# A change to a kernel

A Trainium2 kernel in raw Bass for eight cores. Each change is traced through the code before it is run; then its result is given, and at the end why.

## The inputs

From the reference program:

~~~python
D_MODEL = 1024
BATCH = 4
SEQ = 4096
DEPTH = 1
MEM_LEN = 256
POOL_WINDOWS = (2, 4, 8, 16)
POOL_GROUPS = 4
POOL_GROUP_DIM = D_MODEL // 8
POOL_WIDTH = POOL_GROUPS * POOL_GROUP_DIM
RET_HEADS = 4
RET_QK_DIM = D_MODEL // 8
RET_V_DIM = D_MODEL // 4
RET_QK_WIDTH = RET_HEADS * RET_QK_DIM
RET_V_WIDTH = RET_HEADS * RET_V_DIM
RET_CHUNK = 128
ROPE_BASE = 10000.0
XA_HEADS = 4
XA_HEAD_DIM = D_MODEL // 8
XA_WIDTH = XA_HEADS * XA_HEAD_DIM
N_BRANCHES = 3
IN_WIDTHS = (POOL_WIDTH, RET_QK_WIDTH, RET_QK_WIDTH, RET_V_WIDTH, RET_V_WIDTH, XA_WIDTH, N_BRANCHES * D_MODEL)
N_GROUPS = 4
EXPERTS_PER_GROUP = 8
TOP_K = 2
D_EXPERT = D_MODEL // 4
LN_EPS = 1e-5
ALPHA = (2.0 * DEPTH) ** 0.25
BETA = (8.0 * DEPTH) ** -0.25
kernel_name = 'hybrid_pool_retention_memory_hmoe'
~~~

The reference program's inputs, by name, type and shape, before any split over the cores:

~~~text
x: float32 [4, 4096, 1024]
mem: float32 [4, 256, 1024]
positions: int32 [4, 4096]
w_in: float32 [1, 1024, 7168]
w_pool_grp: float32 [1, 4, 128, 128]
pool_scale: float32 [1, 512]
ret_gn_w: float32 [1, 4, 256]
w_mem_kv: float32 [1, 1024, 1024]
w_br_pool: float32 [1, 512, 1024]
w_br_ret: float32 [1, 1024, 1024]
w_br_xa: float32 [1, 512, 1024]
w_out: float32 [1, 1024, 1024]
ln1_w: float32 [1, 1024]
ln1_b: float32 [1, 1024]
w_grp_router: float32 [1, 1024, 4]
b_grp_router: float32 [1, 4]
w_exp_router: float32 [1, 1024, 32]
b_exp_router: float32 [1, 32]
w_exp_gate: float32 [1, 4, 8, 1024, 256]
w_exp_up: float32 [1, 4, 8, 1024, 256]
w_exp_down: float32 [1, 4, 8, 256, 1024]
ln2_w: float32 [1, 1024]
ln2_b: float32 [1, 1024]
~~~

## The kernel

This version passes the check below. Parts that the changes do not touch are left out, as marked.

~~~python
from contextlib import ExitStack
import numpy as np
import concourse.bass as bass
import concourse.mybir as mybir
from concourse.bass_utils import run_bass_kernel_spmd
F32 = mybir.dt.float32
BF16 = mybir.dt.bfloat16
I32 = mybir.dt.int32
ALU = mybir.AluOpType
AF = mybir.ActivationFunctionType
AX = mybir.AxisListType
D = 1024
SEQ = 4096
T = 2048
NT = 16
# ... lines 16 to 22 left out
NSLOT = 6
# ... lines 24 to 29 left out
COL_POOL, COL_Q, COL_K, COL_V, COL_G, COL_XQ, COL_GATE = 0, 512, 1024, 1536, 2560, 3584, 4096
EARLY = ("wk", "wv0", "wv1", "wq", "wg0", "wg1", "gt1a", "gt1b", "wbr0", "wbr1", "wxq", "wmk", "wmv", "wpool", "gt0a", "gt0b", "gt2a",
         "gt2b", "wbp", "wbx", "wo0", "wo1")
def build_program():
# ... lines 34 to 44 left out
    pool_scale = din("pool_scale", [128, 4])
# ... lines 46 to 55 left out
    c_misc = din("c_misc", [128, 96])
# ... lines 57 to 60 left out
    wb_gu = nc.dram_tensor("wb_gu", [NEXP * 128, 4096], BF16, kind="Internal").ap()
    wb_d = nc.dram_tensor("wb_d", [NEXP * 128, 2048], BF16, kind="Internal").ap()
    c_ident = din("c_ident", [128, 128])
    c_invf = din("c_invf", [128, 64])
    c_mask = din("c_mask", [128, 128])
    c_ret = din("c_ret", [128, 76])
    c_invcnt = din("c_invcnt", [128, 4, 16])
    y_out = nc.dram_tensor("y_out", [T, D], F32, kind="ExternalOutput").ap()
    with ExitStack() as es:
# ... lines 70 to 74 left out
        M = sb("M", [128, 8, T], BF16)
        ACC = sb("ACC", [128, NT, D], F32)
        ring = [sb(f"ring{i}", [128, 4096], BF16) for i in range(NSLOT)]
        UN = sb("UN", [128, 3072], F32)
        lnw = sb("lnw", [128, D], F32)
        lnb = sb("lnb", [128, D], F32)
        identb = sb("identb", [128, 128], BF16)
        invf = sb("invf", [128, 64], F32)
        cret = sb("cret", [128, 76], F32)
        invcnt = sb("invcnt", [128, 4, 16], F32)
        pscale = sb("pscale", [128, 4], F32)
# ... lines 86 to 97 left out
        cmisc = sb("cmisc", [128, 96], F32)
# ... lines 99 to 107 left out
        pcol1 = cmisc[:, 13:14]
        jrow = cmisc[:, 16:16 + NDYN]
        e256 = cmisc[:, 32:64]
        dbase = cmisc[:, 64:96]
        h4 = lambda ap: ap.rearrange("p (h c) -> p h c", h=4)
        kdp = cret[:, 0:64]
        kdec = cret[:, 64:68]
        eps2 = cret[:, 68:72]
        mhalf = cret[:, 72:76]
        mask = small[:, 128:256]
        S = h4(lnw[:])
        S_bf = [h4(lnb[:, i * 512:(i + 1) * 512].bitcast(BF16)) for i in range(2)]
# ... lines 120 to 125 left out
        Mb = M[:].rearrange("p k t -> p (k t)")
# ... lines 127 to 136 left out
        PB = [es.enter_context(nc.psum_tensor(f"pb{i}", [128, 1024], F32)) for i in range(4)]
        def bank(i):
            return PB[i // 2][:, (i % 2) * 512:(i % 2) * 512 + 512]
        def bank_bf(i):
            return bank(i).bitcast(BF16)
        xT = A[:]
        SC0 = 32768
        Z = acc_bf16(0, 8 * T).rearrange("p (k t) -> p k t", k=8)
        XP = acc_bf16(SC0, NT * D).rearrange("p (t d) -> p t d", t=NT)
        place_ap = [r[:] for r in ring] + [acc_bf16(SC0 + i * 8192, 4096) for i in range(4)]
        tab_own = UN[:].rearrange("p (t c) -> p t c", t=NT)
        tab_prev = m_f32(0, NT * 192).rearrange("p (t c) -> p t c", t=NT)
# ... lines 149 to 157 stand in the diff
                       "wo0": 0, "wo1": 3}
        exp_place = [4, 5, 1, 2, 0, 3]
        units = []
# ... lines 161 to 191 left out
        def w8(name):
            return place(name).rearrange("p (k n) -> p k n", k=8)
# ... lines 194 to 199 left out
        done_with = {"wk": (s_kq, NT), "wv0": (s_v, NT), "wv1": (s_v, NT), "wq": (s_kq, NT), "wg0": (s_g, NT), "wg1": (s_g, NT),
                     "gt1a": (s_gt1, 16), "gt1b": (s_gt1, 32), "wbr0": (s_br1, 16), "wbr1": (s_br1, 32), "wpool": (s_u, 16),
                     "gt0a": (s_gt02, 32), "gt0b": (s_gt02, 64), "gt2a": (s_gt02, 32), "gt2b": (s_gt02, 64),
                     "wbp": (s_br02, 64), "wbx": (s_br02, 64), "wmk": (s_km, 4), "wmv": (s_vm, 2), "wxq": (s_xq, 16),
# ... lines 204 to 210 left out
        s_id, s_ct, s_pos, s_con, s_gnw = sem("ident"), sem("iota_utri"), sem("pos"), sem("consts"), sem("gnw")
# ... lines 212 to 214 left out
        s_tabd, s_tab, s_ini = sem("tabd"), sem("tab"), sem("ini")
        s_t12, s_t34, s_sub, s_kr, s_kd = sem("t12"), sem("t34"), sem("ksub"), sem("krot"), sem("kd")
        s_gp = sem("gsum")
        s_qkr, s_tp, s_qkT, s_sc, s_smk, s_vd = sem("qkrot"), sem("tp"), sem("qkT"), sem("sc"), sem("smk"), sem("vd")
        s_kv, s_S, s_Sbf, s_y, s_yt = sem("kv"), sem("S"), sem("Sbf"), sem("y"), sem("yt")
        s_sg, s_sgw, s_Z = sem("sg"), sem("sgw"), sem("Z")
        s_nm, s_rstd, s_yn, s_yret = sem("normsteps"), sem("rstd"), sem("yn"), sem("yret")
        s_sig1, s_mm1, s_sig, s_mm, s_Ma, s_M = sem("sig1"), sem("mm1"), sem("sig"), sem("mm"), sem("Ma"), sem("M")
        s_ub, s_tail, s_ps, s_step, s_grp, s_yp, s_pool = sem("ub"), sem("tail"), sem("pooled"), sem("pstep"), sem("grp"), sem("yp"), sem("pool")
        s_mem, s_KmT, s_Vm, s_xqT, s_se, s_mx, s_ex = sem("mem"), sem("KmT"), sem("Vm"), sem("xqT"), sem("scores"), sem("max"), sem("exp_")
# ... lines 225 to 235 left out
        s_st = [sem(f"st{i}") for i in range(4)]
        def sp_consts(e):
# ... lines 238 to 244 stand in the diff
        def act_table(e, which):
            e.wait_ge(s_tabd, 5 * which + 5)
            e.activation(out=tabs[1 - which][:, :, 0:128], in_=tmpA, func=AF.Sin, scale=float(-2.0 * np.pi)).then_inc(s_tab, 1)
            e.wait_ge(s_tab, 2 * which + 1)
            e.copy(out=tabs[1 - which][:, :, 128:192], in_=tabs[1 - which][:, :, 0:64]).then_inc(s_tab, 1)
        def dve_table(e, which, part):
            if part == 0:
                e.tensor_tensor(out=tmpA[:, :, 0:64], in0=posf[:, 1 - which, :].unsqueeze(2).broadcast_to([128, NT, 64]),
                                in1=invf[:].unsqueeze(1).broadcast_to([128, NT, 64]), op=ALU.mult).then_inc(s_tabd, 1)
# ... lines 254 to 261 left out
            else:
                e.scalar_tensor_tensor(out=tmpA, in0=tmpA, scalar=0.5, in1=tmpA, op0=ALU.is_gt, op1=ALU.subtract).then_inc(s_tabd, 1)
# ... lines 264 to 270 stand in the diff
            e.tensor_copy(out=wr_hif, in_=wr_hi[:]).then_inc(s_ini, 1)
            e.wait_ge(s_ini, 3)
            e.tensor_tensor(out=wr_lo[:], in0=wr32, in1=wr_hif, op=ALU.subtract).then_inc(s_ini, 1)
# ... lines 274 to 293 left out
        def pe_prev_k(e, t):
# ... lines 295 to 299 left out
            wv = w8("wk")
            for k in range(8):
                ins = e.matmul(bank(t % 2), lhsT=Z[:, k, t * 128:(t + 1) * 128], rhs=wv[:, k, :], start=(k == 0), stop=(k == 7))
            ins.then_inc(s_k, 1)
        def pe_prev_G(e, t):
            e.wait_ge(s_kd, t + 1)
            for c in range(4):
                ins = e.matmul(bank(2 + c), lhsT=XP[:, t, c * 128:(c + 1) * 128], rhs=kd[:, t, :], start=(t == 0), stop=(t == NT - 1))
            if t == NT - 1:
                ins.then_inc(s_gp, 1)
        def pe_prev(e):
# ... lines 311 to 321 left out
            for c in range(4, 8):
                for t in range(NT):
                    ins = e.matmul(bank(G_bank[c]), lhsT=XP[:, t, c * 128:(c + 1) * 128], rhs=kd[:, t, :], start=(t == 0), stop=(t == NT - 1))
                ins.then_inc(s_gp, 1)
        def pe_prev_S(e):
# ... lines 327 to 330 left out
            for h in range(4):
                wv = w8(("wv0", "wv1")[h // 2])
                for k in range(8):
                    ins = e.matmul(bank(2 + h)[:, 0:256], lhsT=G(k)[:, h * 128:(h + 1) * 128], rhs=wv[:, k, (h % 2) * 256:(h % 2) * 256 + 256],
                                   start=(k == 0), stop=(k == 7))
            ins.then_inc(s_S0, 1)
        def act_xp(e, t):
            e.wait_ge(s_xtp, t + 1)
            if t == NT - 1:
                e.copy(out=xTh[:], in_=tr_bank(t)[:, :, 112:128])
            e.copy(out=Z[:, :, t * 128:(t + 1) * 128], in_=tr_bank(t)).then_inc(s_xT, 1)
# ... lines 342 to 346 left out
            ins.then_inc(s_kd, 1)
        def act_prev(e):
# ... lines 349 to 355 stand in the diff
                    act_xp(e, t + 2)
                if t == 10:
                    act_table(e, 1)
            for c in (0, 2, 4, 6):
                e.wait_ge(s_gp, max(1, c - 2))
                if c == 4:
                    e.wait_ge(s_k, NT)
# ... lines 363 to 368 stand in the diff
        def dve_prev_rot(e, t):
            src = h4(bank(t % 2))
# ... lines 371 to 378 left out
            e.tensor_tensor(out=t12, in0=src, in1=cs1, op=ALU.mult).then_inc(s_t12, 1)
            e.tensor_tensor(out=pt34, in0=src, in1=cs2, op=ALU.mult).then_inc(s_t34, 1)
            e.wait_ge(s_t12, t + 1)
            e.tensor_tensor(out=t12[:, :, 0:64], in0=t12[:, :, 0:64], in1=t12[:, :, 64:128], op=ALU.subtract).then_inc(s_sub, 1)
            e.wait_ge(s_t34, t + 1)
# ... lines 384 to 400 stand in the diff
                e.tensor_copy(out=G(c), in_=bank(G_bank[c])).then_inc(s_kr, 1)
        h8 = lambda ap: ap.rearrange("p (h c) -> p h c", h=8)
        t12 = h8(m_f32(0, 1024))
        t34 = h8(m_f32(4096, 1024))
        qk = h8(m_bf16(8192, 1024))
        vd = [h4(m_bf16(10240 + i * 2048, 1024)) for i in range(2)]
# ... lines 407 to 417 left out
        kqps, yps, vps = PB[0], h4(PB[1][:]), h4(PB[2][:])
        tp6 = bank_bf(6).rearrange("p (k c) -> p k c", k=8)
        yt7 = bank_bf(7).rearrange("p (k c) -> p k c", k=8)
        sc7 = h4(bank(7))
# ... lines 422 to 425 left out
        def pe_two(e, t, pr, names, ready):
            for hf in range(2):
                if ready:
                    e.wait_ge(*landed(names[hf]))
                wv = w8(names[hf])
# ... lines 431 to 438 left out
        def pe_tp(e, t):
            e.wait_ge(s_qkr, t + 1)
            for h in range(8):
                ins = e.transpose(out=tp6[:, h, :], in_=qk[:, h, :], identity=identb[:])
            ins.then_inc(s_tp, 1)
        def pe_yT(e, t):
            e.wait_ge(s_yret, t + 1)
            for k in range(8):
                ins = e.transpose(out=yt7[:, k, :], in_=yret[:, k * 128:(k + 1) * 128], identity=identb[:])
            ins.then_inc(s_yt, 1)
        def pe_own(e):
# ... lines 450 to 453 left out
            e.wait_ge(s_S, 1)
            pe_two(e, 0, 2, ("wv0", "wv1"), False).then_inc(s_v, 1)
            pe_tp(e, 0)
            for t in range(NT):
                e.wait_ge(s_vd, t + 1)
                for h in range(4):
                    ins = e.matmul(vps[:, h, :], lhsT=qk[:, 4 + h, :], rhs=vd[t % 2][:, h, :], start=True, stop=True)
                ins.then_inc(s_kv, 1)
                if t + 1 < NT:
                    if t > 0:
                        e.wait_ge(s_sg, t)
                    pe_kq(e, t + 1)
                e.wait_ge(s_qkT, t + 1)
                if t >= 2:
                    e.wait_ge(s_Z, t - 1)
# ... lines 469 to 471 left out
                if t + 1 < NT:
                    e.wait_ge(s_S, t + 2)
                    pe_two(e, t + 1, 2, ("wv0", "wv1"), False).then_inc(s_v, 1)
                    e.wait_ge(s_t34, NT + t + 2)
                else:
                    e.wait_ge(s_sg, t)
                pe_two(e, t, 0, ("wg0", "wg1"), t == 0).then_inc(s_g, 1)
                e.wait_ge(s_smk, t + 1)
                e.wait_ge(s_Sbf, t + 1)
                if t > 0:
                    e.wait_ge(s_yn, t)
                for h in range(4):
                    e.matmul(yps[:, h, :], lhsT=smk[:, h, :], rhs=vd[t % 2][:, h, :], start=True, stop=False)
                    ins = e.matmul(yps[:, h, :], lhsT=qkT[:, h, :], rhs=S_bf[t % 2][:, h, :], start=False, stop=True)
                ins.then_inc(s_y, 1)
                if t + 1 < NT:
# ... lines 488 to 495 stand in the diff
                e.wait_ge(s_y, t - 1)
            for h in range(4):
                ins = e.activation(out=vd[t % 2][:, h, :], in_=vps[:, h, :], func=AF.Identity, scale=kdec[:, h:h + 1])
            ins.then_inc(s_vd, 1)
        def act_yn(e, t):
# ... lines 501 to 505 left out
            ins.then_inc(s_yn, 1)
        def act_Z(e, t):
            e.wait_ge(s_yt, t + 1)
            e.copy(out=Z[:, :, t * 128:(t + 1) * 128], in_=yt7).then_inc(s_Z, 1)
        def act_own(e):
            act_S0(e)
            act_vd(e, 0)
            for t in range(NT):
# ... lines 514 to 516 left out
                e.copy(out=qkT, in_=tp6).then_inc(s_qkT, 1)
                if t >= 2:
                    act_Z(e, t - 2)
# ... lines 520 to 523 left out
                e.wait_ge(s_g, t + 1)
                if t > 0:
                    e.wait_ge(s_sgw, t)
# ... lines 527 to 533 stand in the diff
            cs2 = tab_own[:, t, 0:128].unsqueeze(1).broadcast_to([128, 8, 128])
            n = NT + t + 1
            e.wait_ge(s_kq, t + 1)
# ... lines 537 to 540 left out
            e.tensor_tensor(out=t12, in0=src, in1=cs1, op=ALU.mult).then_inc(s_t12, 1)
            e.tensor_tensor(out=t34, in0=src, in1=cs2, op=ALU.mult).then_inc(s_t34, 1)
            e.wait_ge(s_t12, n)
            if t > 0:
                e.wait_ge(s_tp, t)
                e.wait_ge(s_kv, t)
            e.tensor_tensor(out=qk[:, :, 0:64], in0=t12[:, :, 0:64], in1=t12[:, :, 64:128], op=ALU.subtract)
            e.wait_ge(s_t34, n)
            e.tensor_tensor(out=qk[:, :, 64:128], in0=t34[:, :, 0:64], in1=t34[:, :, 64:128], op=ALU.add).then_inc(s_qkr, 1)
        def dve_norm(e, t):
# ... lines 551 to 553 left out
            ins.then_inc(s_nm, 1)
            e.wait_ge(s_nm, 4 * t + 1)
            for h in range(4):
# ... lines 557 to 563 stand in the diff
            e.scalar_tensor_tensor(out=nm, in0=mv[:, :, 0], scalar=-1.0, in1=rstd, op0=ALU.mult, op1=ALU.mult).then_inc(s_nm, 1)
        def pool_rstd(e, t):
            e.wait_ge(s_nm, 4 * t + 3)
            if t > 0:
                e.wait_ge(s_yn, t)
            e.tensor_tensor(out=rstd, in0=ve, in1=mhalf, op=ALU.pow).then_inc(s_rstd, 1)
        def dve_yret(e, t):
            e.wait_ge(s_yn, t + 1)
            e.wait_ge(s_sgw, t + 1)
            if t > 0:
                e.wait_ge(s_yt, t)
            e.tensor_tensor(out=yret, in0=yn, in1=sgw, op=ALU.mult).then_inc(s_yret, 1)
        def dve_own(e):
            e.wait_ge(s_tab, 4)
            e.wait_ge(s_gp, 5)
            dve_rot(e, 0)
            for t in range(NT):
                if t > 0:
                    dve_norm(e, t - 1)
                e.wait_ge(s_kv, t + 1)
                e.wait_ge(s_S, t + 1)
                e.wait_ge(s_Sbf, t + 1)
                if t + 1 < NT:
# ... lines 587 to 592 stand in the diff
                    e.wait_ge(s_y, t)
                e.tensor_tensor(out=smk, in0=sc7, in1=mask.unsqueeze(1).broadcast_to([128, 4, 128]), op=ALU.mult).then_inc(s_smk, 1)
# ... lines 595 to 600 stand in the diff
            if t >= 2:
                e.wait_ge(s_y, t - 1)
            for h in range(4):
                ins = e.tensor_scalar(out=S_bf[t % 2][:, h, :], in0=S[:, h, :], scalar1=GAMC[h], scalar2=None, op0=ALU.mult)
            ins.then_inc(s_Sbf, 1)
        def pool_sgw(e, t):
            e.wait_ge(s_sg, t + 1)
# ... lines 608 to 611 left out
            for i in range(2):
                ins = e.tensor_tensor(out=sgw[:, i * 512:(i + 1) * 512], in0=sg[:, i * 512:(i + 1) * 512], in1=gnw[i], op=ALU.mult)
            ins.then_inc(s_sgw, 1)
        memT = UN[:, 0:1024].bitcast(BF16).rearrange("p (k m) -> p k m", k=8)
        KmT = UN[:, 1024:1536].bitcast(BF16).rearrange("p (h m) -> p h m", h=4)
# ... lines 617 to 626 stand in the diff
                    e.wait_ge(*landed(gn))
                    e.wait_ge(*landed(bn))
                if it >= 2:
                    e.wait_ge(s_sig1, it - 1)
                for k in range(8):
                    ins = e.matmul(bank(b), lhsT=w8(gn)[:, k, jc], rhs=xT[:, k, cols], start=(k == 0), stop=(k == 7))
                ins.then_inc(s_gt1, 1)
                if it >= 2:
                    e.wait_ge(s_mm1, it - 1)
                for k in range(8):
                    ins = e.matmul(bank(2 + b), lhsT=w8(bn)[:, k, jc], rhs=Z[:, k, cols], start=(k == 0), stop=(k == 7))
                ins.then_inc(s_br1, 1)
        def act_merge1(e):
            e.wait_ge(s_qkr, NT)
            for it in range(32):
# ... lines 642 to 652 stand in the diff
        XA0 = SC0 + 16384
        YX, YP = Z[:, 0:4, :], Z[:, 4:8, :]
        xqT = [h4(t_[:].bitcast(BF16)) for t_ in (lnw, lnb)]
        P = h4(acc_f32(XA0, 1024))
        Pn = acc_bf16(XA0 + 4096, 1024)
        pT = acc_bf16(XA0 + 6144, 1024).rearrange("p (q s) -> p q s", q=8)
# ... lines 659 to 663 left out
        rs = [small[:, 64 + i * 4:68 + i * 4] for i in range(2)]
        scps = h4(PB[1][:])
        pt4 = bank_bf(4).rearrange("p (q s) -> p q s", q=8)
        pv5 = h4(bank(5))
        def pe_mem(e):
            e.wait_ge(s_mem, 16)
            e.wait_ge(*landed("wmk"))
            for h in range(4):
                for k in range(8):
                    ins = e.matmul(bank(4 + h)[:, 0:256], lhsT=w8("wmk")[:, k, h * 128:(h + 1) * 128], rhs=memT[:, k, :], start=(k == 0), stop=(k == 7))
                ins.then_inc(s_km, 1)
            e.wait_ge(*landed("wmv"))
            for c in range(2):
                e.wait_ge(s_KmT, c + 1)
                for k in range(8):
                    ins = e.matmul(bank(4 + c), lhsT=memT[:, k, c * 128:(c + 1) * 128], rhs=w8("wmv")[:, k, :], start=(k == 0), stop=(k == 7))
                ins.then_inc(s_vm, 1)
        def act_mem(e):
            for h in range(4):
                e.wait_ge(s_km, h + 1)
                e.copy(out=KmT[:, h, :], in_=bank(4 + h)[:, 0:256]).then_inc(s_KmT, 1)
            for c in range(2):
                e.wait_ge(s_vm, c + 1)
                e.copy(out=Vm[:, c, :], in_=bank(4 + c)).then_inc(s_Vm, 1)
        def pe_xq(e, n):
            g, h = n // 4, n % 4
            if n == 0:
                e.wait_ge(*landed("wxq"))
                e.wait_ge(s_sig1, 32)
            if n >= 2:
                e.wait_ge(s_xqT, n - 1)
            for k in range(8):
                ins = e.matmul(bank(n % 2), lhsT=w8("wxq")[:, k, h * 128:(h + 1) * 128], rhs=xT[:, k, g * 512:(g + 1) * 512],
                               start=(k == 0), stop=(k == 7))
            ins.then_inc(s_xq, 1)
        def pe_sc(e, i):
            if i % 4 == 0:
                e.wait_ge(s_xqT, i + 4)
            if i == 0:
                e.wait_ge(s_KmT, 4)
                e.wait_ge(s_mm1, 32)
            else:
                e.wait_ge(s_ex, i)
            for h in range(4):
                ins = e.matmul(scps[:, h, :], lhsT=xqT[i // 4 % 2][:, h, (i % 4) * 128:(i % 4) * 128 + 128], rhs=KmT[:, h, :], start=True, stop=True)
            ins.then_inc(s_se, 1)
        def pe_pt(e, i):
            e.wait_ge(s_pn, i + 1)
            if i == 0:
                e.wait_ge(s_Vm, 2)
            else:
                e.wait_ge(s_pT, i)
            for q in range(8):
                ins = e.transpose(out=pt4[:, q, :], in_=Pn[:, q * 128:(q + 1) * 128], identity=identb[:])
            ins.then_inc(s_pt, 1)
        def pe_pv(e, i):
# ... lines 720 to 722 left out
            for h in range(4):
                for c in range(2):
                    ins = e.matmul(pv5[:, h, :], lhsT=Vm[:, c, h * 128:(h + 1) * 128], rhs=pT[:, 2 * h + c, :], start=(c == 0), stop=(c == 1))
            ins.then_inc(s_pv, 1)
        def pe_pool(e, i):
            gi, g = i // NG, i % NG
            wpv = w8("wpool")
            if i == 0:
                e.wait_ge(*landed("wpool"))
                e.wait_ge(s_KmT, 4)
            else:
                e.wait_ge(s_ub, i)
            if g == 0:
                if i >= 2:
                    e.wait_ge(s_yp, i - 1)
                for k in range(8):
                    ins = e.matmul(bank(7)[:, 0:16], lhsT=wpv[:, k, gi * 128:(gi + 1) * 128], rhs=xTh[:, k, :], start=(k == 0), stop=(k == 7))
            for k in range(8):
                ins = e.matmul(bank(6), lhsT=wpv[:, k, gi * 128:(gi + 1) * 128], rhs=xT[:, k, g * 512:(g + 1) * 512],
                               start=(k == 0), stop=(k == 7))
            ins.then_inc(s_u, 1)
        def pe_grp(e, i):
# ... lines 745 to 749 left out
            e.matmul(bank(7), lhsT=wgrp_b[:, i // NG, :], rhs=pooled, start=True, stop=True).then_inc(s_grp, 1)
# ... lines 751 to 765 left out
        def act_xq(e, n):
# ... lines 767 to 770 left out
            e.activation(out=xqT[g % 2][:, h, :], in_=bank(n % 2), func=AF.Copy, scale=XSC).then_inc(s_xqT, 1)
# ... lines 772 to 778 left out
        def act_pool(e, i):
# ... lines 780 to 789 left out
            e.copy(out=ub[0][:, 16:UW], in_=bank(6)).then_inc(s_ub, 1)
        def act_tail(e, i):
            if i % NG < NG - 1:
                e.wait_ge(s_step, i + 1)
                e.wait_ge(s_ps, i + 1)
                e.copy(out=ub[0][:, 0:16], in_=ub[0][:, UW - 16:UW]).then_inc(s_tail, 1)
        def act_yp(e, i):
            gi, g = i // NG, i % NG
            e.wait_ge(s_grp, i + 1)
            e.activation(out=YP[:, gi, g * 512:(g + 1) * 512], in_=bank(7), func=AF.Identity, scale=pscale[:, gi:gi + 1]).then_inc(s_yp, 1)
        def act_yx(e, i):
            e.wait_ge(s_pv, i + 1)
            e.copy(out=YX[:, :, i * 128:(i + 1) * 128], in_=pv5).then_inc(s_yx, 1)
        def act_xa(e):
            e.wait_ge(s_yn, NT)
            e.wait_ge(s_S, NT)
# ... lines 806 to 834 left out
        def pool_pn(e, i):
# ... lines 836 to 838 left out
            e.tensor_tensor(out=h4(Pn), in0=P, in1=rs[i % 2].unsqueeze(2).broadcast_to([128, 4, 256]), op=ALU.mult).then_inc(s_pn, 1)
# ... lines 840 to 844 left out
        def dve_pool(e, i):
            gi, g = i // NG, i % NG
            e.wait_ge(s_ub, i + 1)
            if i > 0:
                e.wait_ge(s_ps, i)
            cur = 0
            for s_ in range(gi + 1):
                sh = 1 << s_
                nxt = 1 if cur != 1 else 2
                ins = e.tensor_tensor(out=ub[nxt][:, sh:UW], in0=ub[cur][:, sh:UW], in1=ub[cur][:, 0:UW - sh], op=ALU.add)
                if s_ < gi:
                    ins.then_inc(s_pool, 1)
                    e.wait_ge(s_pool, own())
                cur = nxt
            ins.then_inc(s_step, 1)
            e.wait_ge(s_step, i + 1)
            if i > 0:
                e.wait_ge(s_grp, i)
            ins = e.scalar_tensor_tensor(out=pooled, in0=ub[cur][:, 16:UW], scalar=float(1.0 / WINS[gi]), in1=ub[0][:, 16:UW],
                                         op0=ALU.mult, op1=ALU.subtract)
            if g == 0:
                ins.then_inc(s_pool, 1)
                e.wait_ge(s_pool, own())
                e.tensor_tensor(out=ub[cur][:, 16:32], in0=ub[cur][:, 16:32], in1=invcnt[:, gi, :], op=ALU.mult).then_inc(s_pool, 1)
                e.wait_ge(s_pool, own())
                ins = e.tensor_tensor(out=pooled[:, 0:16], in0=ub[cur][:, 16:32], in1=ub[0][:, 16:32], op=ALU.subtract)
            ins.then_inc(s_ps, 1)
        def dve_xa(e):
            e.wait_ge(s_yn, NT)
            for i in range(18):
                if i < 16:
                    dve_max(e, i)
# ... lines 877 to 884 stand in the diff
            e.wait_ge(s_yx, 16)
            e.wait_ge(s_yp, 16)
            e.wait_ge(*landed("wbp"))
            e.wait_ge(*landed("wbx"))
            for it in range(32):
                j, g = it // 4, it % 4
                cols = slice(g * 512, (g + 1) * 512)
                jc = slice((j % 4) * 128, (j % 4) * 128 + 128)
                for br in range(2):
                    n = 2 * it + br
                    b = n % 4
                    gn = (("gt0a", "gt0b"), ("gt2a", "gt2b"))[br][it // 16]
                    if it % 16 == 0:
# ... lines 898 to 900 left out
                    for k in range(8):
                        ins = e.matmul(bank(b), lhsT=w8(gn)[:, k, jc], rhs=xT[:, k, cols], start=(k == 0), stop=(k == 7))
# ... lines 903 to 905 left out
                    for k in range(4):
                        ins = e.matmul(bank(4 + b), lhsT=w4(("wbp", "wbx")[br])[:, k, j * 128:(j + 1) * 128], rhs=(YP, YX)[br][:, k, cols],
                                       start=(k == 0), stop=(k == 3))
                    ins.then_inc(s_br02, 1)
        def act_merge02(e):
            e.wait_ge(s_pn, 16)
            e.wait_ge(s_pt, 16)
            for n in range(64):
# ... lines 914 to 916 left out
                e.activation(out=sig[n % 4], in_=bank(n % 4), func=AF.Sigmoid).then_inc(s_sig, 1)
        def dve_merge02(e):
            e.wait_ge(s_yp, 16)
            e.wait_ge(s_ps, 16)
            for it in range(32):
                j, g = it // 4, it % 4
                cols = slice(g * 512, (g + 1) * 512)
                for br in range(2):
                    n = 2 * it + br
                    e.wait_ge(s_br02, n + 1)
                    e.wait_ge(s_sig, n + 1)
                    if it >= 2:
                        e.wait_ge((s_Ma, s_M)[br], it - 1)
                    e.tensor_tensor(out=tm[n % 4], in0=bank(4 + n % 4), in1=sig[n % 4], op=ALU.mult).then_inc(s_mm, 1)
                for br in range(2):
                    n = 2 * it + br
                    e.wait_ge(s_mm, n + 1)
                    if br == 1:
                        e.wait_ge(s_Ma, it + 1)
                    e.tensor_tensor(out=M[:, j, cols], in0=M[:, j, cols], in1=tm[n % 4], op=ALU.add).then_inc((s_Ma, s_M)[br], 1)
# ... lines 937 to 948 left out
        def sp_out(e):
            e.wait_ge(s_yx, 16)
            e.wait_ge(s_se, 16)
            e.dma_start(out=lnw[:], in_=ln1_w.partition_broadcast(128)).then_inc(s_lnw, 16)
            e.dma_start(out=lnb[:], in_=ln1_b.partition_broadcast(128)).then_inc(s_lnw, 16)
# ... lines 954 to 1006 left out
        def act_out(e):
            act_out_sqrt(e, 0)
            act_out_norm(e, 0)
            for t in range(NT):
# ... lines 1011 to 1015 left out
                e.copy(out=hib, in_=buf).then_inc(s_hib, 1)
                e.wait_ge(s_hib, t + 1)
                e.copy(out=ACC[:, t, :], in_=hib).then_inc(s_accc, 1)
# ... lines 1019 to 1025 left out
                e.copy(out=x1T[:, :, t * 128:(t + 1) * 128], in_=bank_bf(4 + 2 * (t % 2)).rearrange("p (k c) -> p k c", k=8)).then_inc(s_x1T, 1)
        def dve_out_res(e, t):
# ... lines 1028 to 1031 left out
            e.scalar_tensor_tensor(out=buf, in0=buf, scalar=ALPHA, in1=PB[t % 2][:], op0=ALU.mult, op1=ALU.add).then_inc(s_res, 1)
# ... lines 1033 to 1042 left out
        def dve_out_rstd(e, t):
# ... lines 1044 to 1047 left out
            e.scalar_tensor_tensor(out=nmr, in0=mv1[:, 0:1], scalar=-1.0, in1=r1, op0=ALU.mult, op1=ALU.mult).then_inc(s_nmr, 1)
        def dve_out_w(e, t):
# ... lines 1050 to 1052 left out
            e.tensor_tensor(out=xo[t % 2], in0=xo[t % 2], in1=lnw[:], op=ALU.mult).then_inc(s_lw, 1)
        def dve_out_b(e, t):
            e.wait_ge(s_lw, t + 1)
            e.tensor_tensor(out=xo[t % 2], in0=xo[t % 2], in1=lnb[:], op=ALU.add).then_inc(s_x1, 1)
# ... lines 1057 to 1118 left out
        XGT = [Ab[:, 8192 + i * 2048:8192 + (i + 1) * 2048].rearrange("p (k s) -> p k s", k=8) for i in range(2)]
# ... lines 1120 to 1132 left out
        def dve_sort(e):
# ... lines 1134 to 1140 left out
            e.scalar_tensor_tensor(out=tg, in0=Lgs, scalar=0.0, in1=io4, op0=ALU.is_equal, op1=ALU.mult).then_inc(s_sort, 1)
# ... lines 1142 to 1146 left out
            e.tensor_tensor(out=E4Mg, in0=E4, in1=oh.unsqueeze(3).broadcast_to([128, NT, 4, 8]), op=ALU.mult).then_inc(s_sort, 1)
# ... lines 1148 to 1150 left out
            for src, m, eq, ii, mk in ((sel, m1, eq1, i1, mk1), (sel2, m2, eq2, i2, mk2)):
                if src is sel2:
                    e.scalar_tensor_tensor(out=sel2, in0=mk1, scalar=-1.0e30, in1=sel, op0=ALU.mult, op1=ALU.add).then_inc(s_sort, 1)
# ... lines 1154 to 1158 left out
                e.tensor_tensor(out=eq, in0=eq, in1=io8, op=ALU.mult).then_inc(s_sort, 1)
# ... lines 1160 to 1190 left out
            e.scalar_tensor_tensor(out=Dv, in0=exf, scalar=128.0, in1=dbase, op0=ALU.mult, op1=ALU.add).then_inc(s_sort, 1)
# ... lines 1192 to 1224 left out
            e.scalar_tensor_tensor(out=ldst, in0=lps[:, NCOL:2 * NCOL], scalar=128.0, in1=ldd, op0=ALU.mult, op1=ALU.add).then_inc(s_sort, 1)
# ... lines 1226 to 1234 left out
            e.scalar_tensor_tensor(out=idw[:], in0=edyn, scalar=128.0, in1=pcol0.broadcast_to([128, NDYN]), op0=ALU.mult, op1=ALU.add).then_inc(s_idx, 1)
# ... lines 1236 to 1245 left out
            e.tensor_tensor(out=w1, in0=w1, in1=pgrp, op=ALU.mult).then_inc(s_sort, 1)
            e.wait_ge(s_sort, step())
            e.tensor_tensor(out=w2, in0=e2, in1=w1, op=ALU.mult).then_inc(s_idx, 1)
# ... lines 1249 to 1316 left out
        def evict_trans(e, u, odd):
            for s, c in enumerate(cols_of[u]):
# ... lines 1319 to 1325 left out
                dst = XGT[u % 2][:, :, s * 128:(s + 1) * 128]
                if odd:
                    e.tensor_copy(out=dst, in_=pt).then_inc(s_xgD, 1)
                else:
                    e.copy(out=dst, in_=pt).then_inc(s_xgA, 1)
# ... lines 1331 to 1363 left out
        def evict_down(e, u, odd):
            for c in cols_of[u]:
# ... lines 1366 to 1373 left out
                else:
                    e.copy(out=yb[q % NYB], in_=PB[1 + q % 2][:]).then_inc(s_ybA, 1)
# ... lines 1376 to 1385 left out
        def act_moe(e):
            evict_trans(e, 0, 0)
            for i in range(NU + 1):
                if i + 1 < NU:
                    evict_trans(e, i + 1, 0)
                if i < NU:
# ... lines 1392 to 1395 left out
                    e.activation(out=sa[i % 2][:, :, 0:n], in_=bank(0).rearrange("p (c n) -> p c n", c=2)[:, :, 0:n], func=AF.Silu).then_inc(s_sa, 1)
                if i > 0:
                    evict_down(e, i - 1, 0)
        def dve_moe(e):
            evict_trans(e, 0, 1)
            for i in range(NU + 1):
                if i + 1 < NU:
                    evict_trans(e, i + 1, 1)
                if i < NU:
# ... lines 1405 to 1409 left out
                    e.tensor_tensor(out=hT[i % 2][:, :, 0:n], in0=bank(1).rearrange("p (c n) -> p c n", c=2)[:, :, 0:n],
                                    in1=sa[i % 2][:, :, 0:n], op=ALU.mult).then_inc(s_hT, 1)
# ... lines 1412 to 1451 left out
        def dve_final(e):
            e.wait_ge(s_idx, 3)
            e.wait_ge(s_lnw, 64)
            for i in range(NT + 2):
                if i < NT:
                    a = ACC[:, i, :]
                    for k, w in ((0, w1), (1, w2)):
# ... lines 1459 to 1463 left out
                        e.scalar_tensor_tensor(out=a, in0=YL[b], scalar=w[:, i:i + 1], in1=a, op0=ALU.mult, op1=ALU.add).then_inc(s_fa, 1)
                if 0 < i <= NT:
# ... lines 1466 to 1468 left out
                    e.tensor_scalar(out=nmean, in0=sm, scalar1=-1.0 / D, scalar2=None, op0=ALU.mult).then_inc(s_fd, 1)
# ... lines 1470 to 1472 left out
                    e.tensor_tensor(out=nm_, in0=nmean, in1=r_, op=ALU.mult).then_inc(s_fd, 1)
                if i > 1:
# ... lines 1475 to 1477 left out
                    e.tensor_tensor(out=o, in0=o, in1=lnw[:], op=ALU.mult).then_inc(s_fw, 1)
                    e.wait_ge(s_fw, t + 1)
                    e.tensor_tensor(out=o, in0=o, in1=lnb[:], op=ALU.add).then_inc(s_fb, 1)
# ... lines 1481 to 1492 left out
        def pool_cast(e, n):
            for _ in range(n):
# ... lines 1495 to 1497 left out
                dst = wb_d[rows, :] if part == 2 else wb_gu[rows, part * 2048:(part + 1) * 2048]
                e.dma_start(out=dst, in_=src).then_inc(s_wc[ei // 8], 16)
        def pool_front(e):
# ... lines 1501 to 1511 left out
            e.wait_ge(s_ini, 4)
# ... lines 1513 to 1531 left out
        def pool_prog(e):
# ... lines 1533 to 1538 left out
            e.dma_start(out=memT, in_=memT_in.rearrange("p (k m) -> p k m", k=8)).then_inc(s_mem, 16)
            for it in range(32):
                e.wait_ge(s_mm1, it + 1)
# ... lines 1542 to 1553 left out
            for it in range(32):
                e.wait_ge(s_M, it + 1)
# ... lines 1556 to 1581 left out
        def sp_prog(e):
# ... lines 1583 to 1590 left out
            e.dma_start(out=lnw[:], in_=ln2_w.partition_broadcast(128)).then_inc(s_lnw, 16)
            e.dma_start(out=lnb[:], in_=ln2_b.partition_broadcast(128)).then_inc(s_lnw, 16)
# ... lines 1593 to 1644 left out
def _consts(hf):
# ... lines 1646 to 1663 left out
    c["c_invcnt"] = np.tile(ic[None, :, :], (128, 1, 1)).astype(np.float32)
# ... lines 1665 to 1676 left out
def kernel(x, mem, positions, w_in, w_pool_grp, pool_scale, ret_gn_w, w_mem_kv, w_br_pool, w_br_ret,
# ... lines 1678 to 1684 left out
    cols = {"wpool": COL_POOL, "wq": COL_Q, "wk": COL_K, "wv0": COL_V, "wv1": COL_V + 512, "wg0": COL_G, "wg1": COL_G + 512, "wxq": COL_XQ,
# ... lines 1686 to 1727 left out
~~~

## The check

Each version is built for the chip and then run in the instruction-level simulator with its race detector on. The run must end, and the outputs must be finite and agree with the reference within bounds. A version can fail by a data race, a semaphore race, a deadlock, NaN or inf, wrong values, a read of memory that it has not written, or a refusal by the build. The simulator fills memory that was never written with NaN and refuses most reads of bytes that still belong to an earlier tile.

## Change 1, to the kernel above

~~~diff
--- before.py
+++ after.py
@@ -149,9 +149,9 @@
         tabs = (tab_own, tab_prev)
         tmpA = ring[3][:].bitcast(F32).rearrange("p (t c) -> p t c", t=NT)
         tmpI = ring[4][:].bitcast(I32).rearrange("p (t c) -> p t c", t=NT)
-        wgrp_f = ring[5][:].bitcast(F32)[:, 0:512].rearrange("p (g d) -> p g d", g=4)
-        wr32 = ring[5][:].bitcast(F32)[:, 800:1088].rearrange("p (k n) -> p k n", k=8)
-        wr_hif = ring[5][:].bitcast(F32)[:, 512:800].rearrange("p (k n) -> p k n", k=8)
+        wgrp_f = lnw[:, 0:512].rearrange("p (g d) -> p g d", g=4)
+        wr32 = lnw[:, 512:800].rearrange("p (k n) -> p k n", k=8)
+        wr_hif = lnb[:, 0:288].rearrange("p (k n) -> p k n", k=8)
         early = list(EARLY)
         early_place = {"wk": 0, "wv0": 1, "wv1": 2, "wq": 3, "wg0": 4, "wg1": 5, "gt1a": 6, "gt1b": 7, "wbr0": 8, "wbr1": 9,
                        "wxq": 0, "wmk": 1, "wmv": 2, "wpool": 3, "gt0a": 4, "gt0b": 5, "gt2a": 6, "gt2b": 7, "wbp": 1, "wbx": 2,
@@ -238,7 +238,8 @@
             e.dma_start(out=posi[:, 0, :], in_=pos_own).then_inc(s_pos, 16)
             e.dma_start(out=posi[:, 1, :], in_=pos_prev).then_inc(s_pos, 16)
             e.dma_start(out=invf[:], in_=c_invf).then_inc(s_pos, 16)
-            for dst, src_ in ((cret[:], c_ret), (mask, c_mask), (invcnt[:], c_invcnt), (pscale[:], pool_scale), (cmisc[:], c_misc),
+            e.dma_start(out=cret[:], in_=c_ret).then_inc(s_pos, 16)
+            for dst, src_ in ((mask, c_mask), (invcnt[:], c_invcnt), (pscale[:], pool_scale), (cmisc[:], c_misc),
                               (wr32, w_router.rearrange("(k p) n -> p k n", p=128)), (br32[:], b_router[0].partition_broadcast(128)),
                               (wgrp_f, w_pool_grp.rearrange("g c d -> c g d"))):
                 e.dma_start(out=dst, in_=src_).then_inc(s_con, 16)
@@ -264,7 +265,7 @@
         def dve_consts(e):
             e.memset(onesb[:], 1.0)
             e.memset(epsT[:], LN_EPS)
-            e.wait_ge(s_con, 128)
+            e.wait_ge(s_con, 112)
             e.tensor_copy(out=wgrp_b[:], in_=wgrp_f)
             e.tensor_copy(out=wr_hi[:], in_=wr32).then_inc(s_ini, 1)
             e.wait_ge(s_ini, 2)
@@ -349,7 +350,7 @@
             act_xp(e, 0)
             act_xp(e, 1)
             act_table(e, 0)
-            e.wait_ge(s_con, 128)
+            e.wait_ge(s_pos, 64)
             for t in range(NT):
                 act_kd(e, t)
                 if t + 2 < NT:
@@ -363,6 +364,7 @@
                 e.copy(out=G(c), in_=bank(G_bank[c])).then_inc(s_xT, 1)
         def act_S0(e):
             e.wait_ge(s_S0, 1)
+            e.wait_ge(s_ini, 4)
             for h in range(4):
                 ins = e.copy(out=S[:, h, :], in_=bank(2 + h)[:, 0:256])
             ins.then_inc(s_S, 1)
@@ -384,17 +386,17 @@
             e.wait_ge(s_sub, t + 1)
             e.tensor_tensor(out=t12[:, :, 64:128], in0=pt34[:, :, 0:64], in1=pt34[:, :, 64:128], op=ALU.add).then_inc(s_kr, 1)
         def dve_prev(e):
-            e.wait_ge(s_pos, 48)
+            e.wait_ge(s_pos, 64)
             e.tensor_copy(out=posf[:], in_=posi[:]).then_inc(s_ini, 1)
             e.wait_ge(s_ini, 1)
             for part in range(5):
                 dve_table(e, 0, part)
-            dve_consts(e)
             e.wait_ge(s_tab, 2)
             for t in range(NT):
                 dve_prev_rot(e, t)
                 if t % 2 == 0 and t < 10:
                     dve_table(e, 1, t // 2)
+            dve_consts(e)
             e.wait_ge(s_kd, NT)
             for c in (1, 3, 5, 7):
                 e.wait_ge(s_gp, max(1, c - 2))
@@ -488,8 +490,6 @@
                     pe_tp(e, t + 1)
                 if t > 0:
                     pe_yT(e, t - 1)
-            e.wait_ge(s_Z, NT - 1)
-            pe_yT(e, NT - 1)
         def act_vd(e, t):
             e.wait_ge(s_v, t + 1)
             if t >= 2:
@@ -527,7 +527,6 @@
                 e.activation(out=sg, in_=PB[0][:], func=AF.Silu).then_inc(s_sg, 1)
             act_Z(e, NT - 2)
             act_yn(e, NT - 1)
-            act_Z(e, NT - 1)
         def dve_rot(e, t):
             src = h8(PB[0][:])
             cs1 = tab_own[:, t, 64:192].unsqueeze(1).broadcast_to([128, 8, 128])
@@ -557,7 +556,10 @@
                 ins = e.bn_aggr(out=mv[:, h, :], in_=stt[:, h, :])
             ins.then_inc(s_nm, 1)
             e.wait_ge(s_nm, 4 * t + 2)
+            if t > 0:
+                e.wait_ge(s_rstd, t)
             e.tensor_tensor(out=ve, in0=mv[:, :, 1], in1=eps2, op=ALU.add).then_inc(s_nm, 1)
+        def dve_nm(e, t):
             if t > 0:
                 e.wait_ge(s_yn, t)
             e.wait_ge(s_rstd, t + 1)
@@ -587,6 +589,9 @@
                     for h in range(4):
                         ins = e.scalar_tensor_tensor(out=S[:, h, :], in0=S[:, h, :], scalar=GAMC[h], in1=vps[:, h, :], op0=ALU.mult, op1=ALU.add)
                     ins.then_inc(s_S, 1)
+                if t > 0:
+                    dve_nm(e, t - 1)
+                if t + 1 < NT:
                     dve_rot(e, t + 1)
                 e.wait_ge(s_sc, t + 1)
                 if t > 0:
@@ -595,6 +600,7 @@
                 if t > 0:
                     dve_yret(e, t - 1)
             dve_norm(e, NT - 1)
+            dve_nm(e, NT - 1)
             dve_yret(e, NT - 1)
         def pool_Sbf(e, t):
             e.wait_ge(s_S, t + 1)
@@ -617,10 +623,14 @@
         Vm = UN[:, 1536:2048].bitcast(BF16).rearrange("p (c n) -> p c n", c=2)
         sig1 = [UN[:, 2048 + i * 512:2560 + i * 512] for i in range(2)]
         def pe_merge1(e):
-            e.wait_ge(s_Z, NT)
             for it in range(32):
                 j, g, b = it // 4, it % 4, it % 2
                 cols = slice(g * 512, (g + 1) * 512)
+                if it == 3:
+                    e.wait_ge(s_Z, NT - 1)
+                    pe_yT(e, NT - 1)
+                if it < 4:
+                    e.wait_ge(s_Z, 4 * it + 4)
                 jc = slice((j % 4) * 128, (j % 4) * 128 + 128)
                 gn, bn = ("gt1a", "gt1b")[it // 16], ("wbr0", "wbr1")[it // 16]
                 if it % 16 == 0:
@@ -642,11 +652,15 @@
                 e.wait_ge(s_gt1, it + 1)
                 if it >= 2:
                     e.wait_ge(s_mm1, it - 1)
+                if it == 3:
+                    act_Z(e, NT - 1)
                 e.activation(out=sig1[it % 2], in_=bank(it % 2), func=AF.Sigmoid).then_inc(s_sig1, 1)
         def dve_merge1(e):
-            e.wait_ge(s_yt, NT)
+            e.wait_ge(s_yn, NT)
             for it in range(32):
                 j, g, b = it // 4, it % 4, it % 2
+                if it == 7:
+                    e.wait_ge(s_yt, NT)
                 e.wait_ge(s_br1, it + 1)
                 e.wait_ge(s_sig1, it + 1)
                 e.tensor_tensor(out=M[:, j, g * 512:(g + 1) * 512], in0=bank(2 + b), in1=sig1[b], op=ALU.mult).then_inc(s_mm1, 1)
@@ -877,8 +891,8 @@
                 if 1 <= i <= 16:
                     dve_pT(e, i - 1)
                 if i < 16:
+                    dve_pool(e, i)
                     dve_rs(e, i)
-                    dve_pool(e, i)
         sig = [acc_f32(XA0 + i * 2048, 512) for i in range(4)]
         tm = [acc_bf16(XA0 + 8192 + i * 1024, 512) for i in range(4)]
         def pe_merge02(e):
~~~

### Trace

1. Hunks in order.
 - `wgrp_f`, `wr32` move from ring[5] to `lnw`, and `wr_hif` to `lnb`.
 - `sp_consts`: the `cret` load moves from `s_con` to `s_pos`.
 - `dve_consts`: 128 becomes 112.
 - `act_prev`: waits `s_pos` 64 in place of `s_con` 128.
 - `act_S0`: adds `s_ini` 4.
 - `dve_prev`: 48 becomes 64, and `dve_consts` moves behind the rotation loop.
 - `pe_own`, `act_own`: the tail `pe_yT(15)` and `act_Z(15)` leave, with a wait on `s_Z` 15.
 - `dve_norm` is split; `dve_nm` runs later, with a new wait on `s_rstd`.
 - `pe_merge1`: `s_Z` NT becomes 4, 8, 12, 16 over four trips, with `pe_yT(15)` at it=3.
 - `act_merge1`: `act_Z(15)` at it=3.
 - `dve_merge1`: `s_yt` NT becomes `s_yn` NT, with `s_yt` at it=7.
 - `dve_xa`: `dve_rs` and `dve_pool` swap.

2. Counts on the constants. `s_pos` receives posi twice, invf and cret: 4 × 16 = 64. The `s_con` list now has mask, invcnt, pscale, cmisc, wr32, br32 and wgrp_f: 7 × 16 = 112. Both match their waits. ACT needs `kdec` and `kdp` from `cret`, which 64 covers.

3. Staging in `lnw` and `lnb`. `wgrp_f` uses columns 0–511 and `wr32` 512–799 of 1024; `wr_hif` uses 0–287 of `lnb`. They do not overlap. `S` is all of `lnw`, and its first printed write is in `act_S0`. Could that write overtake the DVE reads of the staging? `e.wait_ge(s_ini, 4)` follows the subtraction that reads `wr32` and `wr_hif`, and the earlier wgrp copy sits ahead of it on DVE's strict FIFO. `S_bf[0]` is written by Pool after `s_S`, hence after `s_ini` 4. This place closes.

4. Does moving `dve_consts` later stall Pool's `e.wait_ge(s_ini, 4)`? What Pool does afterwards is in left-out lines, so nothing is concluded. ACT reaches `act_S0` only after `act_prev`, and DVE reaches `dve_consts` after 16 rotations, which need `s_tab` and `s_k`, not `s_ini` 4 by any printed line.

5. The norm split. For t, `s_nm` gets 4t+1, 4t+2 and 4t+3 in `dve_norm`, and 4t+4 from `dve_nm`. Pool waits 4t+3, then raises `s_rstd` to t+1, which `dve_nm` awaits. At t=0 there are no extra waits. At t=7, `dve_norm(7)` awaits `s_rstd` 7, already seen by `dve_nm(6)`. At t=15 the tail calls `dve_norm`, `dve_nm`, `dve_yret` in that order. `mv` is read by `dve_nm(t)` before the next `dve_norm` on the same queue. No cycle is visible.

6. The merge gate. Formerly `e.wait_ge(s_Z, NT)` preceded every merge matmul. What did it order besides Z? Z(15) needs yT(15), which needs yret 16, which needs `s_yn` 16 and `s_sgw` 16, and the latter needs `s_sg` 16. So it also ordered the last readers of banks 0 to 3. The new first trip waits only `s_Z` 4, plus the landings of gt1a and wbr0.

7. Bank 0 by hand. At t=15 `pe_two(e, 15, 0, ...)` fills PB[0], banks 0 and 1, and raises `s_g` to 16. ACT then runs `e.activation(out=sg, in_=PB[0][:], func=AF.Silu).then_inc(s_sg, 1)`. PE's later waits are `s_smk` 16, `s_Sbf` 16, `s_yn` 15, then in `pe_yT(14)` `s_yret` 15, then `s_Z` 4. yret 15 requires `s_yn` 15 and `s_sgw` 15, which reaches back only to `s_sg` 15. Then it=0 writes `bank(0)`. No printed wait makes PE see `s_sg` 16, so write and read are unordered.

8. Banks 2 and 3. `yps = h4(PB[1][:])` is banks 2 and 3. y(15) finishes with `s_y` 16, after which `dve_norm(15)` and `act_yn(15)` work on it; their bodies are partly left out, but `pe_own` guards every rewrite of yps with `e.wait_ge(s_yn, t)`. At it=0 PE writes `bank(2 + b)` = bank 2 without any wait on `s_yn` 16, as `s_mm1` is awaited only from it=2. At it=1 it writes bank 3 the same way. The time available is short: eight transposes and eight 512-column gate matmuls, against bn statistics, Pool's power, DVE's nm and an ACT pass. The overlap is real in time, too. The Trainium skill's PSUM page says two engines on one bank and quadrant at once raise a collision rather than being arbitrated.

9. Can a weight landing supply the order? gt1a and wbr0 have places 6 and 8, inside the XP area, which the prev phase frees. The load code is left out; nothing printed ties those landings to `s_sg` 16 or `s_yn` 16. Could `pe_mem` run in between and order PE behind ACT? It writes bank 7 with no wait on `s_Z`, whereas the old tail left `act_Z(15)` reading bank 7, so in the passing kernel it fits only behind the merge.

10. Trip it=3. PE: `e.wait_ge(s_Z, NT - 1)`, `pe_yT(15)`, then `e.wait_ge(s_Z, 4 * it + 4)` = 16, all ahead of the gate matmuls that raise `s_gt1` from 3 to 4. ACT: `e.wait_ge(s_gt1, it + 1)` = 4 comes before `act_Z(e, NT - 1)`. The `s_Z` calls before that are 0–13 in the loop and 14 in the tail, 15 in all. PE awaits 16 from ACT while ACT awaits 4 from PE: a cycle on every schedule, provided the run gets that far.

11. `dve_merge1`: trips 0–6 write M up to j=1, g=2, which is bytes 0–7167, over t12 and t34, both DVE-owned. it=7 waits `s_yt` 16. The place of yret is left out, so that stays open. The `dve_xa` swap keeps both calls in trip i; the body of `dve_rs` is left out.

12. Weighing. Two faults stand. The unordered PSUM accesses on banks 0, 2 and 3 happen at trips 0 and 1 of the merge; the cycle on `s_gt1` and `s_Z` happens at trip 3. The race is met first, because trips 0 and 1 come before trip 3; the removed `s_Z` NT wait and the moved `pe_yT(15)` were what ordered PE behind the last readers of those banks. If the detector let it by, the run would stop in the deadlock. The forecast is a data race in PSUM, with deadlock as the close second.

Verdict before the run: it fails with a data race (chance of passing: 2 in 100).

### Result

The version failed with a data race.

~~~text
PsumBankConflict: PSUM bank conflict (core 0): PE WRITE(pb0) and the earlier Activation READ(pb0) both use PSUM bank 0, partitions 0-31, and nothing orders them: the earlier instruction is Activation instruction #263 and engine PE is only synchronized with Activation instructions through #262.
Prior Instruction I-8822 : ACT Activation out=[dt.float32@M_set+4352:[[8192, 128], [1, 1024]]] in=[dt.float32@pb0_set:[[1024, 128], [1, 1024]], 0, 1, 0] func=ActivationFunctionType.Silu  update:S[s_sg]++1
Current Instruction I-1991 :  PE Matmult out=[dt.float32@pb0_set:[[1024, 128], [1, 512]]] in=[dt.bfloat16@A_set:[[16384, 128], [1, 512]], dt.bfloat16@ACC_set+16384:[[32768, 128], [1, 128]]] start_tensor_calc=True stop_tensor_calc=False tile_size=(128, 128) tile_position=(0, 0) 
~~~

## Trying a fix

Step 7 found this: Activation #263 is the last Silu read of pb0, raising s_sg to 16, and PE's it=0 gate matmul waits only through #262. PE needs s_sg NT there and, by step 8, s_yn NT before bank 2; step 10's cycle needs the s_Z wait behind the gates.

~~~diff
--- before.py
+++ after.py
@@ -630,6 +630,6 @@
                     e.wait_ge(s_Z, NT - 1)
                     pe_yT(e, NT - 1)
-                if it < 4:
-                    e.wait_ge(s_Z, 4 * it + 4)
+                if it == 0:
+                    e.wait_ge(s_sg, NT)
                 jc = slice((j % 4) * 128, (j % 4) * 128 + 128)
                 gn, bn = ("gt1a", "gt1b")[it // 16], ("wbr0", "wbr1")[it // 16]
@@ -642,4 +642,8 @@
                     ins = e.matmul(bank(b), lhsT=w8(gn)[:, k, jc], rhs=xT[:, k, cols], start=(k == 0), stop=(k == 7))
                 ins.then_inc(s_gt1, 1)
+                if it == 0:
+                    e.wait_ge(s_yn, NT)
+                if it < 4:
+                    e.wait_ge(s_Z, 4 * it + 4)
                 if it >= 2:
                     e.wait_ge(s_mm1, it - 1)
~~~

s_sg 16 orders the Silu before banks 0 and 1 are rewritten, and s_yn 16 orders the norm readers of banks 2 and 3. Neither count needs the merge. At it=3 the gates now raise s_gt1 to 4 before PE awaits s_Z 16, so act_Z(15) can run. The remaining risk is in left-out lines: M overlays released at it=7, and the dve_rs and dve_pool swap, which this run had not reached. Chance of passing: 84 in 100.

The patched version passed the check.

The run confirms that no reported race and no deadlock remains; it was not run on a chip. The patch cures the fault and keeps the staggered merge. The gate products now follow `s_sg` 16, and the branch products follow `s_yn` 16. No run tested the `s_yn` wait or the moved `s_Z` wait alone. "Neither count needs the merge" and the claim on the readers of banks 2 and 3 rested partly on left-out lines of `act_own`, `act_yn` and `dve_norm`.

## Why change 1 failed

The old `e.wait_ge(s_Z, NT)` protected the banks through a chain: Z(15) needs yT(15), hence `yret` 16, hence `s_sgw` 16 and `s_yn` 16. The deciding rule is the one in the message: two engines use one PSUM bank and quadrant and nothing orders them; the Trainium skill's PSUM page says of the chip that two engines on one bank and quadrant at once raise a collision, with wrong reads and no arbitration. A chip is exposed if the accesses overlap in time; not run there.

The trace in hindsight. The forecast was right, and step 7 decided it. Recounted: `s_pos` 64, `s_con` 112 and `s_Z` 15 before the moved `act_Z(e, NT - 1)` are correct. Step 12's list of banks 0, 2 and 3 leaves out bank 1: the same Silu reads all of `PB[0][:]`, and the gate matmul of trip 1 writes `bank(1)` with no wait on `s_sg` 16 or `s_sig1`; in the patched version the wait at trip 0 covers it too. Step 8's claim on banks 2 and 3 was not the reported pair, and step 10's cycle was not reached. The patched version orders both, but no run showed either as a failure. Of the five counts that `pe_merge1` awaits on `s_Z` in the change, 4, 8 and 12 add nothing, since `pe_own` has already awaited 14; the wait for 15 orders the read of bank 7 in `act_Z(e, NT - 2)` before `pe_yT(e, NT - 1)`, and the wait for 16 orders the last part of Z before its use. Step 8's "The overlap is real in time" is a guess. Steps 4, 9 and 11 rested on left-out lines.

To carry over. When a wait at a phase boundary is weakened so work can start earlier, list every PSUM bank that the new first instructions use and recount which semaphore value still covers each bank's last access, read or write, by another engine.
